# TensorE warm-up matmuls added around the MoE routing step, with their PSUM scratch columns relocated

A Trainium2 kernel in raw Bass, reviewed for correctness before it was run.

## The reference

~~~python
import jax
import jax.numpy as jnp
from jax import lax
import numpy as np
D_MODEL = 1024
BATCH = 1
SEQ = 256
DEPTH = 2
DEC_BATCH = 8
DEC_SEQ = 8
PAST_LEN = 2048
PAGE_SIZE = 128
N_META = 16
MIX_WIDTH = D_MODEL
POOL_WIDTH = MIX_WIDTH // 2
CONV_WIDTH = MIX_WIDTH - POOL_WIDTH
POOL_WINDOWS = (2, 4, 8, 16)
N_POOL_GROUPS = len(POOL_WINDOWS)
POOL_GROUP = POOL_WIDTH // N_POOL_GROUPS
POOL_BUF = max(POOL_WINDOWS) - 1
CONV_KERNEL = 31
CONV_BUF = CONV_KERNEL - 1
IN_COLS = POOL_WIDTH + 2 * CONV_WIDTH
D_FF = ((8 * D_MODEL // 3 + 255) // 256) * 256
N_EXPERTS = 8
TOP_K = 2
EXPERT_FF = 7 * D_MODEL // 2
N_DENSE = (DEPTH + 1) // 2
N_MOE = DEPTH // 2
RMS_EPS = 1e-6
LN_EPS = 1e-5
kernel_name = 'hybrid_pool_conformer_conv_decoder_step'
def _rmsnorm(x, g):
    xf = x.astype(jnp.float32)
    y = xf * lax.rsqrt(jnp.mean(xf * xf, axis=-1, keepdims=True) + RMS_EPS)
    return (y * g.astype(jnp.float32)).astype(x.dtype)
def _layernorm(x, g, b):
    xf = x.astype(jnp.float32)
    mu = jnp.mean(xf, axis=-1, keepdims=True)
    var = jnp.mean(jnp.square(xf - mu), axis=-1, keepdims=True)
    y = (xf - mu) * lax.rsqrt(var + LN_EPS)
    return (y * g.astype(jnp.float32) + b.astype(jnp.float32)).astype(x.dtype)
def _pool_mixer(u_past, u_new, start_pos, w_grp, scale):
    n_past = u_past.shape[1]
    ext = jnp.concatenate([u_past.astype(u_new.dtype), u_new], axis=1)
    length = ext.shape[1]
    cs = jnp.cumsum(ext.astype(jnp.float32), axis=1)
    cs0 = jnp.pad(cs, ((0, 0), (1, 0), (0, 0)))
    rows = jnp.arange(n_past, length)
    pos = start_pos + rows
    pooled = []
    for g, win in enumerate(POOL_WINDOWS):
        ch = slice(g * POOL_GROUP, (g + 1) * POOL_GROUP)
        lo = jnp.maximum(rows + 1 - win, 0)
        s = cs0[:, rows + 1, ch] - cs0[:, lo, ch]
        cnt = jnp.minimum(pos + 1, win).astype(jnp.float32)
        pooled.append(s / cnt[None, :, None])
    pooled = jnp.concatenate(pooled, axis=-1) - u_new.astype(jnp.float32)
    b, t, _ = u_new.shape
    pg = pooled.astype(u_new.dtype).reshape(b, t, N_POOL_GROUPS, POOL_GROUP)
    out = jnp.einsum('btgc,gcd->btgd', pg, w_grp).reshape(b, t, POOL_WIDTH) * scale
    return out, ext[:, length - POOL_BUF:]
def _conv_module(a_past, z, dw_w, dw_b, ln_g, ln_b, pw_w):
    v = z[..., :CONV_WIDTH] * jax.nn.sigmoid(z[..., CONV_WIDTH:])
    ext = jnp.concatenate([a_past.astype(v.dtype), v], axis=1)
    y = lax.conv_general_dilated(
        ext, dw_w[:, None, :].astype(v.dtype), window_strides=(1,), padding='VALID',
        dimension_numbers=('NWC', 'WIO', 'NWC'), feature_group_count=CONV_WIDTH) + dw_b
    y = jax.nn.silu(_layernorm(y, ln_g, ln_b))
    return y @ pw_w, ext[:, ext.shape[1] - CONV_BUF:]
def _swiglu(x, wg, wu, wd):
    return (jax.nn.silu(x @ wg) * (x @ wu)) @ wd
def _moe(x, router_w, wg, wu, wd):
    b, t, d = x.shape
    xf = x.reshape(b * t, d)
    logits = (xf @ router_w).astype(jnp.float32)
    top_val, top_idx = lax.top_k(logits, TOP_K)
    gates = jax.nn.softmax(top_val, axis=-1)
    combine = jnp.sum(jax.nn.one_hot(top_idx, N_EXPERTS, dtype=jnp.float32) * gates[..., None], axis=1)
    y = jnp.zeros((b * t, d), jnp.float32)
    for e in range(N_EXPERTS):
        y = y + combine[:, e:e + 1] * _swiglu(xf, wg[e], wu[e], wd[e]).astype(jnp.float32)
    return y.astype(x.dtype).reshape(b, t, d)
def _trunk(h, pool_pasts, conv_pasts, pool_start, norm1_g, w_in, pool_w, pool_scale, conv_dw_w, conv_dw_b,
           conv_ln_g, conv_ln_b, conv_pw_w, w_out, norm2_g, ffn_w_gate, ffn_w_up, ffn_w_down,
           router_w, moe_w_gate, moe_w_up, moe_w_down):
    new_pool, new_conv = [], []
    for l in range(DEPTH):
        hn = _rmsnorm(h, norm1_g[l])
        u = hn @ w_in[l]
        pool_out, pool_buf = _pool_mixer(pool_pasts[l], u[..., :POOL_WIDTH], pool_start, pool_w[l], pool_scale[l])
        conv_out, conv_buf = _conv_module(conv_pasts[l], u[..., POOL_WIDTH:], conv_dw_w[l], conv_dw_b[l],
                                          conv_ln_g[l], conv_ln_b[l], conv_pw_w[l])
        h = h + jnp.concatenate([pool_out, conv_out], axis=-1) @ w_out[l]
        hn = _rmsnorm(h, norm2_g[l])
        if l % 2 == 0:
            i = l // 2
            h = h + _swiglu(hn, ffn_w_gate[i], ffn_w_up[i], ffn_w_down[i])
        else:
            i = l // 2
            h = h + _moe(hn, router_w[i], moe_w_gate[i], moe_w_up[i], moe_w_down[i])
        new_pool.append(pool_buf)
        new_conv.append(conv_buf)
    return h, jnp.stack(new_pool), jnp.stack(new_conv)
def setup_inputs(seed: int = 0) -> dict:
    key = jax.random.key(seed)
    ks = jax.random.split(key, 24)
    f32 = jnp.float32
    def nrm(k, shape, scale):
        return jax.random.normal(k, shape, f32) * scale
    return {
        'x_prompt': nrm(ks[0], (BATCH, SEQ, D_MODEL), 1.0),
        'x_sample': nrm(ks[1], (DEC_BATCH, DEC_SEQ, D_MODEL), 1.0),
        'state_pool': nrm(ks[2], (DEPTH, DEC_BATCH, POOL_BUF, POOL_WIDTH), 1.0),
        'state_conv': nrm(ks[3], (DEPTH, DEC_BATCH, CONV_BUF, CONV_WIDTH), 0.5),
        'meta_tokens': nrm(ks[4], (N_META, D_MODEL), 1.0),
        'norm1_g': 1.0 + nrm(ks[5], (DEPTH, D_MODEL), 0.02),
        'w_in': nrm(ks[6], (DEPTH, D_MODEL, IN_COLS), D_MODEL ** -0.5),
        'pool_w': nrm(ks[7], (DEPTH, N_POOL_GROUPS, POOL_GROUP, POOL_GROUP), POOL_GROUP ** -0.5),
        'pool_scale': 1.0 + nrm(ks[8], (DEPTH, POOL_WIDTH), 0.02),
        'conv_dw_w': nrm(ks[9], (DEPTH, CONV_KERNEL, CONV_WIDTH), CONV_KERNEL ** -0.5),
        'conv_dw_b': nrm(ks[10], (DEPTH, CONV_WIDTH), 0.02),
        'conv_ln_g': 1.0 + nrm(ks[11], (DEPTH, CONV_WIDTH), 0.02),
        'conv_ln_b': nrm(ks[12], (DEPTH, CONV_WIDTH), 0.02),
        'conv_pw_w': nrm(ks[13], (DEPTH, CONV_WIDTH, CONV_WIDTH), CONV_WIDTH ** -0.5),
        'w_out': nrm(ks[14], (DEPTH, MIX_WIDTH, D_MODEL), MIX_WIDTH ** -0.5),
        'norm2_g': 1.0 + nrm(ks[15], (DEPTH, D_MODEL), 0.02),
        'ffn_w_gate': nrm(ks[16], (N_DENSE, D_MODEL, D_FF), D_MODEL ** -0.5),
        'ffn_w_up': nrm(ks[17], (N_DENSE, D_MODEL, D_FF), D_MODEL ** -0.5),
        'ffn_w_down': nrm(ks[18], (N_DENSE, D_FF, D_MODEL), D_FF ** -0.5),
        'router_w': nrm(ks[19], (N_MOE, D_MODEL, N_EXPERTS), D_MODEL ** -0.5),
        'moe_w_gate': nrm(ks[20], (N_MOE, N_EXPERTS, D_MODEL, EXPERT_FF), D_MODEL ** -0.5),
        'moe_w_up': nrm(ks[21], (N_MOE, N_EXPERTS, D_MODEL, EXPERT_FF), D_MODEL ** -0.5),
        'moe_w_down': nrm(ks[22], (N_MOE, N_EXPERTS, EXPERT_FF, D_MODEL), EXPERT_FF ** -0.5),
        'final_norm_g': 1.0 + nrm(ks[23], (D_MODEL,), 0.02),
    }
def reference(x_prompt, x_sample, state_pool, state_conv, meta_tokens, norm1_g, w_in, pool_w, pool_scale,
              conv_dw_w, conv_dw_b, conv_ln_g, conv_ln_b, conv_pw_w, w_out, norm2_g, ffn_w_gate, ffn_w_up,
              ffn_w_down, router_w, moe_w_gate, moe_w_up, moe_w_down, final_norm_g):
    weights = (norm1_g, w_in, pool_w, pool_scale, conv_dw_w, conv_dw_b, conv_ln_g, conv_ln_b, conv_pw_w,
               w_out, norm2_g, ffn_w_gate, ffn_w_up, ffn_w_down, router_w, moe_w_gate, moe_w_up, moe_w_down)
    b = x_prompt.shape[0]
    meta = jnp.broadcast_to(meta_tokens[None].astype(x_prompt.dtype), (b, N_META, D_MODEL))
    hp = jnp.concatenate([meta, x_prompt], axis=1)
    zp = jnp.zeros((DEPTH, b, 0, POOL_WIDTH), x_prompt.dtype)
    zc = jnp.zeros((DEPTH, b, CONV_BUF, CONV_WIDTH), x_prompt.dtype)
    hp, new_pool_p, new_conv_p = _trunk(hp, zp, zc, 0, *weights)
    y_prompt = _rmsnorm(hp[:, N_META:], final_norm_g)
    hs, new_pool_s, new_conv_s = _trunk(x_sample, state_pool, state_conv, PAST_LEN - POOL_BUF, *weights)
    y_sample = _rmsnorm(hs, final_norm_g)
    return (y_prompt, y_sample, new_pool_p, new_conv_p, new_pool_s, new_conv_s)
_drawn_inputs = setup_inputs
def setup_inputs(seed=0):
    import zlib
    import numpy as np
    out = dict(_drawn_inputs(seed))
    spreads = {}
    factors = {}
    for name, (base, spread) in spreads.items():
        noise = np.random.default_rng([zlib.crc32(name.encode()), seed]).standard_normal(out[name].shape)
        drawn = base * np.exp(spread * noise) if base else spread * noise
        out[name] = jnp.asarray(drawn.astype(out[name].dtype))
    for name, factor in factors.items():
        out[name] = (out[name] * factor).astype(out[name].dtype)
    return out
~~~

## The kernel before

This version passed the check below.

Parts that the change does not touch are left out, as marked.

~~~python
import math
from contextlib import ExitStack
import concourse.bass as bass
from concourse import mybir
F32 = mybir.dt.float32
F32R = mybir.dt.float32r
I32 = mybir.dt.int32
U32 = mybir.dt.uint32
ALU = mybir.AluOpType
ACT = mybir.ActivationFunctionType
AX = mybir.AxisListType
ds = bass.ds
P = 128
MM_BANKS = 6
RAW = 6
SPLIT = 3
SLOT = 2048
RSQRT_SEED = float(0x5F1FFFF9)
def hybrid_trunk(nc, x_prompt, x_sample, state_pool, state_conv, meta_tokens, norm1_g, w_in, pool_w,
                 pool_scale, conv_dw_w, conv_dw_b, conv_ln_g, conv_ln_b, conv_pw_w, w_out, norm2_g,
                 ffn_w_gate, ffn_w_up, ffn_w_down, router_w, moe_w_gate, moe_w_up, moe_w_down,
                 final_norm_g, y_prompt, y_sample, pool_p, conv_p, pool_s, conv_s):
    D = x_prompt.shape[2]
    SEQ, META = x_prompt.shape[1], meta_tokens.shape[0]
    DB, DS = x_sample.shape[0], x_sample.shape[1]
    L = w_in.shape[0]
    PW = state_pool.shape[3]
    CW = state_conv.shape[3]
    PB, CB = state_pool.shape[2], state_conv.shape[2]
    TAPS = conv_dw_w.shape[1]
    FF = ffn_w_gate.shape[2]
    NE = router_w.shape[2]
    EF = moe_w_gate.shape[3]
    KD = D // P
    TP = META + SEQ
    T = TP + DB * DS
    TT = T // 3
    KC = CW // P
    NG = PW // P
    NFT = FF // P
    WINDOWS = [2 << g for g in range(NG)]
    assert (L, KD, KC, NG, T % 3) == (2, 8, 4, 4, 0) and TT <= P
    PSEG, CSEG = PB + TP, CB + TP
    PS1, CS1 = PB + DS, CB + DS
    PEXT, CEXT = PSEG + DB * PS1, CSEG + DB * CS1
    HB = DB // 2
    WIN_ORDER = [2, 4, 3, 5, 1, 0]
    POOL_ORDER = (2, 3, 0, 1)
    PE_TILES, DVE_TILE = (0, 2, 3), 1
    Y_ORDER = (1, 0, 2, 3)
    DIAG_TAPS = SLOT // P
    VAR_AT = ((0, 1, 2), (1, 1, 5))
    WARM = (12, 10)
    PE_TAPS = (TAPS,) * len(PE_TILES)
    DIAG_PARTS = [[(0, DIAG_TAPS), (DIAG_TAPS, n)] for n in PE_TAPS]
    N_DIAG = 2 * len(PE_TILES)
    W_AT, D_AT = (0, 1, 2, 5, 6, 11), (3, 4, 7, 8, 9, 10)
    S_POOL_W, S_PW, S_OUT = 12, 13, 14
    ACT_DIAG = (0, 1, 5)
    MIX_SLOTS = 12 + N_DIAG
    DOWN_PARTS = [[6, 6, 5, 5], [6, 6, 5, 5], [8, 8, 6], [8, 8, 6]]
    FFN_BASE = MIX_SLOTS
    N_GU = 2 * (FF // 256)
    DOWN_BASE = FFN_BASE + N_GU
    MIX_BASE = [0, DOWN_BASE + sum(len(x) for x in DOWN_PARTS)]
    MOE_BASE = MIX_BASE[1] + MIX_SLOTS
    NJ = EF // 512
    ES = 6 * NJ
    assert ES % RAW == 0
    CHUNKS = NE + 6
    def gate_slot(j):
        return 0 if j == 0 else 6 * j - 2
    def up_slot(j):
        return gate_slot(j) + 2
    def down_slot(j):
        return 6 * j + 8 if j < NJ - 1 else 6 * j + 4
    def turn_slot(j):
        return gate_slot(1) if j == 0 else down_slot(j - 1)
    HALF_DONE = (5, KD - 1)
    STATE_AFTER = 3
    GROUP = {}
    def plan(*names):
        for name in names:
            GROUP[name] = len(GROUP)
    plan(*[("x", k) for k in range(KD // 2)], ("params",), *[("x", k) for k in range(KD // 2, KD)])
    for l in range(L):
        plan(*[("win", l, 2 * s + i) for s in WIN_ORDER[:2] for i in (0, 1)])
        plan(("past_pool", l), ("past_conv", l, 0), ("past_conv", l, 1))
        plan(*[("win", l, 2 * WIN_ORDER[2] + i) for i in (0, 1)], ("conv", l, PE_TILES[0]))
        plan(*[("win", l, 2 * s + i) for s in WIN_ORDER[3:5] for i in (0, 1)])
        plan(*[("conv", l, c) for c in PE_TILES[1:]])
        plan(*[("win", l, g) for g in POOL_ORDER[2:]], *[("pool", l, g) for g in POOL_ORDER[:2]])
        plan(*[("pw", l, m) for m in range(KC)], *[("pool", l, g) for g in POOL_ORDER[2:]])
        for m in range(KD):
            plan(("wout", l, m))
            if l == 1 and m == STATE_AFTER:
                plan(*[("state", l, i) for i in range(5)])
            if l == 1 and m in HALF_DONE:
                plan(*[("htok", t, HALF_DONE.index(m)) for t in range(3)])
        if l == 0:
            plan(*[("state", l, i) for i in range(5)])
            plan(*[("gu", u, i) for u in range(FF // 256) for i in range(4)])
            plan(*[("down", m) for m in range(KD)])
    N_GROUPS = len(GROUP)
    xg = nc.dram_tensor("xg", (CHUNKS * P, D), F32, kind="Internal").ap()
    obuf = nc.dram_tensor("obuf", ((CHUNKS + 1) * P, D), F32, kind="Internal").ap()
    last_row = nc.dram_tensor("last_row", (T,), F32, kind="Internal").ap()
    xg_chunks = xg.rearrange("(c p) d -> c p d", p=P)
    obuf_chunks = obuf.rearrange("(c p) d -> c p d", p=P)
    with ExitStack() as ctx:
        def sem(name):
            return ctx.enter_context(nc.semaphore(name))
        def sb(name, shape, dt=F32, at=ctx):
            return at.enter_context(nc.sbuf_tensor(name, shape, dt))
# ... lines 115 to 117 left out
        h = sb("h", [P, KD, T])
        ident = sb("ident", [P, P])
        ones = sb("ones", [P, P])
        before = sb("before", [P, P])
        iota_slot = sb("iota_slot", [P, P])
# ... lines 123 to 223 left out
        ps = ctx.enter_context(nc.psum_tensor("ps", [P, 8, 512], F32))
        SUM_BANK, TOKEN_SUMS = ps[:, 6, 0:T], ps[0:TT, 7, 0:3]
        TAP_BANK, N_TAPS = ps[:, 6, 0:L * KC * TAPS], L * KC * TAPS
        G_, U_, T_, X0, X1 = (ps[:, i, :] for i in (0, 1, 2, 5, 6))
        D_ = ps[:, 3:5, :]
        CONV_SUM = ps[:, 7, P:P + TP]
        LAST_BANKS = [ps[:, i, :] for i in (0, 1, 2, 5, 6, 7)]
# ... lines 231 to 287 left out
        PIECES = token_pieces()
        SRC = {"meta": meta_tokens, "prompt": x_prompt[0], "sample": x_sample.rearrange("a b d -> (a b) d")}
        DST = {"prompt": y_prompt[0], "sample": y_sample.rearrange("a b d -> (a b) d")}
# ... lines 291 to 303 left out
        SUMS = {name: i for i, name in enumerate(
# ... lines 305 to 330 left out
        SLOTS = dense_slots()
# ... lines 332 to 341 left out
        M_ORDER = (*POOL_ORDER[:2], *range(NG, KD), *POOL_ORDER[2:])
        DIAG = {MIX_BASE[l] + D_AT[k]: (l, k) for l in range(L) for k in range(N_DIAG)}
# ... lines 344 to 371 left out
        DENSE_USED, W_BASE = dense_used()
        PASS_USED = [None] * ES
# ... lines 374 to 377 left out
        W_PASS = PASS_USED.count(None)
        N_W = 0
# ... lines 380 to 391 left out
        def split_hi_dense(act, n):
            r, hi, lo = parts(n, slot_size(n))
            if is_diag(n):
# ... lines 395 to 402 left out
                for j in range(taps):
                    at = (l * KC + c) * TAPS + a + j
                    if k in ACT_DIAG:
                        nc.scalar.activation(hi[:, j * P:(j + 1) * P], ident[:], ACT.Copy,
                                             scale=tap_hi[:, at:at + 1].bitcast(F32)).then_inc(diag_hi_act, 1)
                    nc.scalar.activation(lo[:, j * P:(j + 1) * P], ident[:], ACT.Copy, scale=tap_lo[:, at:at + 1]
                                         ).then_inc(diag_lo_done, 1)
                return
# ... lines 411 to 414 left out
        def split_lo_dense(dve, n):
            r, hi, lo = parts(n, slot_size(n))
            if is_diag(n):
# ... lines 418 to 420 left out
                if k not in ACT_DIAG:
# ... lines 422 to 424 left out
                    nc.vector.tensor_tensor(
                        hi.rearrange("p (k n) -> p k n", k=taps), ident[:].unsqueeze(1).broadcast_to([P, taps, P]),
                        tap_hi[:, at:at + taps].bitcast(F32).unsqueeze(2).broadcast_to([P, taps, P]), ALU.mult
                    ).then_inc(diag_hi_dve, 1)
# ... lines 429 to 443 left out
        def _(sp):
# ... lines 445 to 449 left out
            for n, (src, nk, ncol) in enumerate(SLOTS):
# ... lines 451 to 462 left out
                if FFN_BASE + RAW <= n <= FFN_BASE + RAW + CHUNKS:
                    c = n - FFN_BASE - RAW
                    for dst in ([xg_chunks[c]] if c < CHUNKS else []) + [obuf_chunks[c]]:
                        sp.dma_start(dst.rearrange("p (k n) -> p k n", k=KD),
                                     ones[:].unsqueeze(1).broadcast_to([P, KD, P])).then_inc(filled, 16)
            def load_expert(p, e):
                for j in range(NJ):
# ... lines 470 to 513 left out
        def _(pool):
            step = [0]
            def link(ins):
                step[0] += 1
                ins.then_inc(pool_step, 1)
                pool.wait_ge(pool_step, step[0])
            link(nc.gpsimd.memset(ident[:], 0.0))
            link(nc.gpsimd.affine_select(out=ident[:], in_=ident[:], compare_op=ALU.not_equal, fill=1.0,
                                         base=0, pattern=[[-1, P]], channel_multiplier=1))
            link(nc.gpsimd.memset(ones[:], 1.0))
            nc.gpsimd.sem_inc(consts, 1)
            link(nc.gpsimd.memset(before[:], 0.0))
            link(nc.gpsimd.affine_select(out=before[:], in_=before[:], compare_op=ALU.is_ge, fill=1.0,
                                         base=0, pattern=[[-1, P]], channel_multiplier=1))
            link(nc.gpsimd.iota(iota_slot[:], pattern=[[1, P]], base=0, channel_multiplier=0,
                                allow_small_or_imprecise_dtypes=True))
            link(nc.gpsimd.iota(iota_e[:], pattern=[[1, NE]], base=0, channel_multiplier=0,
                                allow_small_or_imprecise_dtypes=True))
            for t in range(16):
                link(nc.gpsimd.memset(inv_cnt[:, t:t + 1], 1.0 / (t + 1)))
# ... lines 534 to 601 left out
            link(nc.gpsimd.iota(extra_base[:], pattern=[[-P, NE]], base=P * (NE - 1), channel_multiplier=0,
                                allow_small_or_imprecise_dtypes=True))
            link(nc.gpsimd.memset(earlier_e[:], 1.0))
            link(nc.gpsimd.affine_select(out=earlier_e[:], in_=earlier_e[:], compare_op=ALU.is_ge, fill=0.0,
# ... lines 606 to 655 left out
            link(nc.gpsimd.iota(slot_id[:], pattern=[[0, 1]], base=0, channel_multiplier=1,
                                allow_small_or_imprecise_dtypes=True))
            pool.wait_ge(last_sent, 16)
            pool.dma_start(last_bc, last_row.rearrange("(a t) -> a t", a=1).broadcast_to([P, T])).then_inc(last_landed, 16)
# ... lines 660 to 672 left out
        FU = FF // 256
        LOOPS = FU // 3
        GU0 = GROUP[("gu", 0, 0)]
        def gu_bank(uu, x):
            return ps[:, (GU0 + 4 * uu + x) % MM_BANKS, 0:T]
        def split_hi_gu(act, i, s):
            r, hi, _ = parts(FFN_BASE + s)
# ... lines 680 to 687 left out
        def _(act):
# ... lines 689 to 702 left out
            def mixer_layer(l):
# ... lines 704 to 715 left out
                def past_rows():
                    act.wait_ge(evac, GROUP[("past_pool", l)])
                    act.wait_ge(mm_done, GROUP[("past_pool", l)] + 1)
                    nc.scalar.activation(
                        pool_ext[:, :, PSEG:PEXT].rearrange("p g (b t) -> p g b t", b=DB)[:, :, :, 0:PB],
                        ps[:, GROUP[("past_pool", l)] % MM_BANKS, 0:NG * DB * PB].rearrange(
                            "p (g b t) -> p g b t", g=NG, b=DB), ACT.Copy).then_inc(evac, 1)
                    for i in (0, 1):
                        act.wait_ge(mm_done, GROUP[("past_conv", l, i)] + 1)
                        nc.scalar.activation(
                            conv_ext[:, 2 * i:2 * i + 2, CSEG:CEXT].rearrange("p g (b t) -> p g b t", b=DB)[:, :, :, 0:CB],
                            ps[:, GROUP[("past_conv", l, i)] % MM_BANKS, 0:2 * DB * CB].rearrange(
                                "p (g b t) -> p g b t", g=2, b=DB), ACT.Copy).then_inc(evac, 1)
                def conv_with_bias(c):
                    act.wait_ge(evac, GROUP[("conv", l, c)])
                    act.wait_ge(mm_done, GROUP[("conv", l, c)] + 1)
                    nc.scalar.activation(y[:, c, 0:TP], ps[:, GROUP[("conv", l, c)] % MM_BANKS, 0:TP], ACT.Identity,
                                         bias=col(l, DWB, c)).then_inc(y_prompt_ready, 1)
                    act.wait_ge(y_prompt_ready, len(PE_TILES) * l + PE_TILES.index(c) + 1)
# ... lines 735 to 757 left out
                def m_high(name, k, scale):
                    act.wait_ge(mm_done, GROUP[name] + 1)
                    nc.scalar.activation(m_hi[:, k, :], ps[:, GROUP[name] % MM_BANKS, 0:T], ACT.Copy, scale=scale
                                         ).then_inc(m_hi_done, 1)
                split_to(b + D_AT[5])
# ... lines 763 to 797 left out
            for k in range(KD // 2, KD):
                act.wait_ge(evac, GROUP[("x", k)])
                act.wait_ge(mm_done, GROUP[("x", k)] + 1)
                nc.scalar.activation(h[:, k, :], ps[:, GROUP[("x", k)] % MM_BANKS, 0:T], ACT.Copy).then_inc(evac, 1)
            x_hi_parts(0, 0, NG1, range(KD // 2))
            act.wait_ge(landed[0], 16)
# ... lines 804 to 839 left out
            for t in range(3):
                act.wait_ge(mm_done, GROUP[("htok", t, 1)] + 1)
                nc.scalar.activation(yt[:, t, 512:1024], ps[0:TT, GROUP[("htok", t, 1)] % MM_BANKS, :], ACT.Copy
                                     ).then_inc(evac, 1)
            token_squares(og[:, 0], [(t, 1) for t in range(3)], lambda t, i: act.wait_ge(evac, GROUP[("htok", t, 1)] + 1), hn_sq)
# ... lines 845 to 859 left out
            def expert_pass(p):
                def after(i):
# ... lines 862 to 871 left out
                    if i == 0:
                        out_copy(p)
                nc.scalar.activation(table_load[:], ones[0:1, 0:1], ACT.Silu)
                for i in range(ES):
                    split_hi_pass(act, p, i)
# ... lines 877 to 898 left out
        def _(dve):
# ... lines 900 to 905 left out
            def bank(name):
                return ps[:, GROUP[name] % MM_BANKS, :]
            def made(name):
                dve.wait_ge(mm_done, GROUP[name] + 1)
# ... lines 910 to 924 left out
            def rstd_by_token(name, n, eps):
# ... lines 926 to 933 left out
                nc.vector.tensor_tensor(spread_in.rearrange("p (t n) -> p t n", t=3),
                                        ident[0:TT, 0:TT].unsqueeze(1).broadcast_to([TT, 3, TT]),
                                        nt[0:TT, :, 1:2].broadcast_to([TT, 3, TT]), ALU.mult
                                        ).then_inc(factors_done, 1)
# ... lines 938 to 964 left out
            def mixer_layer(l):
# ... lines 966 to 975 left out
                def conv_samples(c):
# ... lines 977 to 980 left out
                    for i in (0, 1):
                        past = samples(conv_ext[:, c, CSEG:CEXT])[:, HB * i:HB * (i + 1), :]
                        windows = bass.AP(past.tensor, past.offset, [*past.ap[0:2], [1, DS], [1, TAPS]])
                        link(nc.vector.tensor_tensor(prod_s, windows, taps, ALU.mult))
                        out = y[:, c, TP + HB * DS * i:TP + HB * DS * (i + 1)]
# ... lines 986 to 1199 left out
            dve.wait_ge(logits_done, 1)
            lg = ps[0:TT, 6, 0:3 * NE].rearrange("p (t e) -> p t e", t=3)
            for t in range(3):
                nc.vector.max(out=top[:, t, :], in_=lg[:, t, :]).then_inc(top_done, 1)
# ... lines 1204 to 1226 left out
            dve.wait_ge(ranks_done, 1)
            link(nc.vector.scalar_tensor_tensor(pos0[:], ps[0:TT, 7, 0:3 * NE].rearrange("p (t e) -> p t e", t=3)[:, :, 0],
                                                1.0, hot[:, 0:3, 0], ALU.add, ALU.mult))
            link(nc.vector.tensor_scalar(pos0[:], pos0[:], -1.0, None, ALU.add))
# ... lines 1231 to 1238 left out
            for s in (e_silu, e_f, t_done, ft_lo_done):
                dve.sem_inc(s, 1)
            pick_expert(rank, ps[0:TT, 7, 0:3 * NE].rearrange("p (t e) -> p t e", t=3).unsqueeze(2)
                        .broadcast_to([TT, 3, 2, NE]))
            link(nc.vector.tensor_copy(cnt[:], ps[:, 7, 3 * NE:4 * NE]))
            link(nc.vector.tensor_scalar(extra[:], cnt[:], float(P), None, ALU.is_gt))
            link(nc.vector.scalar_tensor_tensor(extra[:], cnt[:], float(2 * P), extra[:], ALU.is_gt, ALU.add))
# ... lines 1246 to 1322 left out
                add_gathered(1, t, early_gate)
            dve.wait_ge(y_added, 6)
            for i in (0, 1):
                for t in range(3):
                    dve.wait_ge(last_done, 3 * i + t + 1)
                    cols = yt[:, t, 512 * i:512 * (i + 1)]
                    nc.vector.scalar_tensor_tensor(cols, LAST_BANKS[3 * i + t][0:TT, :], out_gate[:, 1, t:t + 1], cols,
                                                   ALU.mult, ALU.add).then_inc(y_added, 1)
            dve.wait_ge(fin_sq, 6)
            link(nc.vector.scalar_tensor_tensor(nt[0:TT, :, 0], nt[0:TT, :, 3], 1e-6 * D, nt[0:TT, :, 2], ALU.add, ALU.add))
            rsqrt(nt[0:TT, :, 0], nt[0:TT, :, 1], nt[0:TT, :, 2], nt[0:TT, :, 3], math.sqrt(D))
            for t in range(3):
                for i in (0, 1):
                    cols = slice(512 * i, 512 * (i + 1))
                    nc.vector.scalar_tensor_tensor(yt[:, t, cols], yt[:, t, cols], nt[0:TT, t, 1:2], gb[:, 1, cols],
                                                   ALU.mult, ALU.mult).then_inc(fin_out, 1)
        @block.tensor
        def _(pe):
            def bank(name):
                return ps[:, GROUP[name] % MM_BANKS, :]
            def group(name):
                q = GROUP[name]
                if q >= MM_BANKS:
                    pe.wait_ge(evac, q - MM_BANKS + 1)
                return ps[:, q % MM_BANKS, :]
            def mm3(out, a_hi, a_lo, b_hi, b_lo, start, stop):
                nc.tensor.matmul(out, a_hi, b_hi, start=start, stop=False)
                nc.tensor.matmul(out, a_hi, b_lo, start=False, stop=False)
                return nc.tensor.matmul(out, a_lo, b_hi, start=False, stop=stop)
            def dense_slot(n, ncol):
                size = slot_size(n)
                _, hi, lo = parts(n, size)
                return (x.rearrange("p (k n) -> p k n", n=ncol) for x in (hi, lo))
            def sums(name, rhs, ready, count):
                i = SUMS[name]
                if i:
                    pe.wait_ge(sums_read, i)
                for c, x in enumerate(rhs):
                    pe.wait_ge(ready, count(c))
                    ins = nc.tensor.matmul(SUM_BANK, ones[:], x, start=(c == 0), stop=(c == len(rhs) - 1))
                ins.then_inc(sums_done, 1)
            def token_sums(name, x, ready, count):
                if SUMS[name]:
                    pe.wait_ge(sums_read, SUMS[name])
                pe.wait_ge(ready, count)
                for t in range(3):
                    ins = nc.tensor.matmul(TOKEN_SUMS[:, t:t + 1], x[:, TT * t:TT * (t + 1)], ones[:, 0:1],
                                           start=True, stop=True)
                ins.then_inc(sums_done, 1)
            def spread(name, n):
                pe.wait_ge(sums_read, SUMS[name])
                pe.wait_ge(factors_done, n)
                nc.tensor.matmul(SUM_BANK, ones[0:TT, :], spread_in, start=True, stop=True).then_inc(sums_done, 1)
            def keep_busy(n):
                for _ in range(n):
                    nc.tensor.matmul(ps[:, 7, 0:P], ident[:], ones[:], start=True, stop=True)
            pe.wait_ge(consts, 1)
            keep_busy(WARM[0])
            pe.wait_ge(x_first, 16 * (len(PIECES) - 2))
            pe.wait_ge(x_landed, 32)
            for k in range(KD):
                if k == KD // 2:
                    pe.wait_ge(par_landed, 16 * 6)
                    out = group(("params",))
                    nc.tensor.transpose(out[:, 0:64], par_rows[:], ident[0:64, 0:64]).then_inc(mm_done, 1)
                out = group(("x", k))
                for t in range(3):
                    ins = nc.tensor.transpose(out[:, TT * t:TT * (t + 1)], x_tok[:, t, P * k:P * (k + 1)], ident[0:TT, 0:TT])
                ins.then_inc(mm_done, 1)
            keep_busy(WARM[1])
            def project(name_of, n, i, ncol, k_ready, between=None):
                out = group(name_of)
                hi, lo = dense_slot(n, ncol)
                nk = slot_size(n) // ncol
                for k in range(nk):
                    if k_ready:
                        k_ready(k)
                    if between:
                        between(k)
                    cols = slice(P * i, P * (i + 1))
                    ins = mm3(out[:, 0:T], hi[:, k, cols], lo[:, k, cols], x_hi[:, k, :], x_lo[:, k, :],
                              k == 0, k == nk - 1)
                ins.then_inc(mm_done, 1)
            def split_ready(n):
                pe.wait_ge(lo_done, n + 1)
            def turn_states(l):
                pe.wait_ge(packed, l + 1)
                srcs = [lambda g: z[:, g, 0:DB * PB],
                        lambda g: y[:, g, 0:HB * CB],
                        lambda g: y[:, g, HB * CB:DB * CB],
                        lambda g: pool_ext[:, g, PSEG - PB:PSEG],
                        lambda g: conv_ext[:, g, CSEG - CB:CSEG]]
                for i, (_, rows) in enumerate(state_dsts(l)):
                    out = group(("state", l, i))
                    for g in range(NG):
                        ins = nc.tensor.transpose(out[0:rows, P * g:P * (g + 1)], srcs[i](g), ident[:])
                    ins.then_inc(mm_done, 1)
            def mixer_layer(l):
                b = MIX_BASE[l]
                def w_in_slot(s, halves=(0, 1), between=None):
                    n = b + W_AT[s]
                    split_ready(n)
                    for i in halves:
                        ready = (lambda k: pe.wait_ge(x_lo_done, KD * 2 * l + k + 1)) if s == 0 and i == 0 else None
                        project(("win", l, 2 * WIN_ORDER[s] + i), n, i, 256, ready, between)
                if l == 0:
                    outs = [group(("win", 0, 2 * WIN_ORDER[0] + i)) for i in (0, 1)]
                    hi, lo = dense_slot(0, 256)
                    for q in (0, 1):
                        if q:
                            split_ready(0)
# ... lines 1434 to 1444 left out
                    for o in range(L * KC):
                        ins = nc.tensor.transpose(TAP_BANK[:, TAPS * o:TAPS * (o + 1)],
                                                  dw_rows[:, o // KC, P * (o % KC):P * (o % KC + 1)],
                                                  ident[0:TAPS, 0:TAPS])
                    ins.then_inc(taps_turned, 1)
                else:
# ... lines 1451 to 1459 left out
                for g in range(NG):
                    ins = nc.tensor.transpose(out[:, n_rows * g:n_rows * (g + 1)], state_io[:, 0, P * g:P * (g + 1)],
                                              ident[0:n_rows, 0:n_rows])
                ins.then_inc(mm_done, 1)
                for i in (0, 1):
                    out = group(("past_conv", l, i))
                    for c in (0, 1):
                        for hb in (0, 1):
                            at = n_rows * (2 * c + hb)
                            ins = nc.tensor.transpose(out[:, at:at + n_rows],
                                                      state_io[:, 1 + hb, P * (2 * i + c):P * (2 * i + c + 1)],
                                                      ident[0:n_rows, 0:n_rows])
                    ins.then_inc(mm_done, 1)
                w_in_slot(2)
                def mean_of(c):
                    pe.wait_ge(y_ready, KC * l + Y_ORDER.index(c) + 1)
                    if c in PE_TILES:
                        pe.wait_ge(y_prompt_ready, len(PE_TILES) * l + PE_TILES.index(c) + 1)
                    return nc.tensor.matmul(SUM_BANK, ones[:], y[:, c, :], start=(c == Y_ORDER[0]), stop=(c == Y_ORDER[-1]))
                hi_taps = [sum(z - a for k, (a, z) in enumerate(sum(DIAG_PARTS, [])) if k in ACT_DIAG) * l]
                hi_slots = [(N_DIAG - len(ACT_DIAG)) * l]
# ... lines 1481 to 1502 left out
                def pool_map(g):
# ... lines 1504 to 1506 left out
                    x = pooled_at(g)
                    mm3(out[:, 0:T], hi[:, g, :], lo[:, g, :], x[0], x[1], True, True).then_inc(mm_done, 1)
                pe.wait_ge(sums_read, SUMS[("mean", l)])
                for c in Y_ORDER:
                    ins = mean_of(c)
                ins.then_inc(sums_done, 1)
                def square_sums():
                    pe.wait_ge(sums_read, SUMS[("var", l)])
                    for c in range(KC):
                        pe.wait_ge(ln_sq, KC * l + c + 1)
                        for t in range(3):
                            ins = nc.tensor.matmul(TOKEN_SUMS[:, t:t + 1], z[:, c, TT * t:TT * (t + 1)], ones[:, 0:1],
                                                   start=(c == 0 and t == 0), stop=(c == KC - 1 and t == 2))
                    ins.then_inc(sums_done, 1)
# ... lines 1521 to 1548 left out
                def logits(k):
# ... lines 1550 to 1553 left out
                    for t in range(3):
                        ins = nc.tensor.matmul(ps[0:TT, 6, NE * t:NE * (t + 1)], h[:, k, TT * t:TT * (t + 1)],
                                               rwg[:, k, :], start=(k == 0 and t == 0), stop=(k == KD - 1 and t == 2))
                    return ins
                for s in range(4):
# ... lines 1559 to 1573 left out
                    if l == 1 and m == KD - 1:
                        logits(KD - 2)
                        logits(KD - 1).then_inc(logits_done, 1)
                    if l == 1 and m == STATE_AFTER:
                        turn_states(1)
                    if l == 1 and m in HALF_DONE:
                        i = HALF_DONE.index(m)
                        for t in range(3):
                            out = group(("htok", t, i))
                            for k in range(4):
                                ins = nc.tensor.transpose(out[0:TT, P * k:P * (k + 1)],
                                                          h[:, 4 * i + k, TT * t:TT * (t + 1)], ident[:])
                            ins.then_inc(mm_done, 1)
                if l == 0:
                    turn_states(0)
            mixer_layer(0)
            sums(("norm", 1), [sqs], sq_ready, lambda c: 1)
            pe.wait_ge(x_lo_done, KD * 2)
            def gate_up(i, uu):
                u = i * 3 + uu
                for s in (0, 1):
                    pe.wait_ge(lo_done, u * 2 + (FFN_BASE + s + 1))
                    hi, lo = dense_slot(FFN_BASE + 2 * uu + s, 256)
                    for x in (0, 1):
                        pe.wait_ge(evac, u * 4 + (GU0 + 2 * s + x - MM_BANKS + 1))
                        for k in range(KD):
                            cols = slice(P * x, P * (x + 1))
                            ins = mm3(gu_bank(uu, 2 * s + x), hi[:, k, cols], lo[:, k, cols], x_hi[:, k, :], x_lo[:, k, :],
                                      k == 0, k == KD - 1)
                        ins.then_inc(mm_done, 1)
            with pe.Fori(0, LOOPS) as i:
                for uu in range(3):
                    gate_up(i, uu)
            for uu in range(FU - 3 * LOOPS):
                gate_up(LOOPS, uu)
            n = DOWN_BASE
            for c, ks in enumerate(DOWN_PARTS):
                outs = [group(("down", 2 * c + i)) for i in (0, 1)]
                k0 = 0
                for part, nk in enumerate(ks):
                    split_ready(n)
                    hi, lo = dense_slot(n, 256)
                    pe.wait_ge(f_lo_done, min(k0 + nk, NFT))
                    for i in (0, 1):
                        for k in range(nk):
                            cols = slice(P * i, P * (i + 1))
                            ins = mm3(outs[i][:, 0:T], hi[:, k, cols], lo[:, k, cols], f_hi[:, k0 + k, :], f_lo[:, k0 + k, :],
                                      k0 + k == 0, k0 + k == NFT - 1)
                        if part == len(ks) - 1:
                            ins.then_inc(mm_done, 1)
                    if part < len(ks) - 1:
                        ins.then_inc(w_used, 1)
                    k0 += nk
                    n += 1
            mixer_layer(1)
            pe.wait_ge(hot_done, 2)
            flat = hot[:].rearrange("p t e -> p (t e)")
            nc.tensor.matmul(ps[:, 7, 0:4 * NE], before[0:TT, :], flat, start=True, stop=False)
            for t in range(3):
                ins = nc.tensor.matmul(ps[:, 7, NE * (t + 1):4 * NE].rearrange("p (u e) -> p u e", e=NE), ones[0:TT, :],
                                       hot[:, t, :].unsqueeze(1).broadcast_to([TT, 3 - t, NE]), start=False, stop=t == 2)
            ins.then_inc(ranks_done, 1)
            pe.wait_ge(hn_done, 6)
            pe.wait_ge(sel_ready, 3)
            for half, out in enumerate((X0, X1)):
                for m in range(4):
                    at = P * (4 * half + m)
                    for t in range(3):
                        ins = nc.tensor.matmul(out[:, P * m:P * (m + 1)], hn[:, t, at:at + P], sel[:, t, :],
                                               start=t == 0, stop=t == 2)
                ins.then_inc(gather_done, 1)
            def gather(p, half):
                for m in range(4 * half, 4 * half + 4):
                    ins = nc.tensor.transpose((X0, X1)[half][:, P * (m % 4):P * (m % 4 + 1)], xs[:, P * m:P * (m + 1)],
                                              ident[:])
                ins.then_inc(gather_done, 1)
            def expert_pass(p):
                def turn(j):
                    pe.wait_ge(e_f, p * NJ + (j + 2))
                    pe.wait_ge(ft_lo_done, p * NJ + (j + 1))
                    for k in range(4):
                        ins = nc.tensor.transpose(T_[:, P * k:P * (k + 1)], act_f[:, P * k:P * (k + 1)], ident[:])
                    ins.then_inc(t_done, 1)
                def hidden(j, slot0, out, done):
                    for half in (0, 1):
                        i = slot0 + half
                        pe.wait_ge(lo_done, p * ES + (MOE_BASE + i + 1))
                        if slot0 == gate_slot(0):
                            pe.wait_ge(xg_lo_done, p * 2 + (half + 1))
                        _, hi, lo = (x.rearrange("p (k n) -> p k n", k=4) for x in parts(MOE_BASE + i))
                        for k in range(4):
                            kk = 4 * half + k
                            ins = mm3(out, xg_hi[:, kk, :], xg_lo[:, kk, :], hi[:, k, :], lo[:, k, :], kk == 0, kk == 7)
                        ins.then_inc(done if half else w_used, 1)
                        if i == turn_slot(0):
                            turn(0)
                def down(j):
                    pe.wait_ge(ft_lo_done, p * NJ + (j + 2))
                    if j == 0:
                        pe.wait_ge(o_done, p * 2 + 2)
                    for half in (0, 1):
                        i = down_slot(j) + half
                        pe.wait_ge(lo_done, p * ES + (MOE_BASE + i + 1))
                        _, hi, lo = (x.rearrange("p (k n) -> p k n", k=2) for x in parts(MOE_BASE + i))
                        last = j == NJ - 1 and half
                        for k, d in ([(k, d) for d in (0, 1) for k in (0, 1)] if last else
                                     [(k, d) for k in (0, 1) for d in (0, 1)]):
                            cols = slice(512 * d, 512 * (d + 1))
                            kk = 2 * half + k
                            ins = mm3(D_[:, d, :], ft_hi[:, j % 2, kk, :], ft_lo[:, j % 2, kk, :], hi[:, k, cols], lo[:, k, cols],
                                      j == 0 and kk == 0, j == NJ - 1 and kk == 3)
                            if last and (k, d) == (1, 0):
                                ins.then_inc(d_half, 1)
                        ins.then_inc(d_done if j == NJ - 1 and half else w_used, 1)
                        if j < NJ - 1 and half == 0:
                            turn(j + 1)
                for j in range(NJ):
                    c = p * NJ + j
# ... lines 1692 to 1711 left out
            for i in (0, 1):
                pe.wait_ge(o_lo_done, i + 1)
                for t in range(3):
                    out = LAST_BANKS[3 * i + t][0:TT, :]
                    cols = slice(512 * i, 512 * (i + 1))
                    nc.tensor.matmul(out, sel_t[:, TT * t:TT * (t + 1)], o_hi[:, cols], start=True, stop=False)
                    nc.tensor.matmul(out, sel_t[:, TT * t:TT * (t + 1)], o_lo[:, cols], start=False, stop=True
                                     ).then_inc(last_done, 1)
_INS = ['x_prompt', 'x_sample', 'state_pool', 'state_conv', 'meta_tokens', 'norm1_g', 'w_in', 'pool_w', 'pool_scale',
        'conv_dw_w', 'conv_dw_b', 'conv_ln_g', 'conv_ln_b', 'conv_pw_w', 'w_out', 'norm2_g', 'ffn_w_gate', 'ffn_w_up',
        'ffn_w_down', 'router_w', 'moe_w_gate', 'moe_w_up', 'moe_w_down', 'final_norm_g']
def kernel(**inputs):
# ... lines 1724 to 1729 left out
    for name in _INS:
        a = _np.ascontiguousarray(inputs[name])
        arrays[f"in_{name}_dram"] = a
        args.append(nc.dram_tensor(f"in_{name}_dram", a.shape, _mybir.dt.from_np(a.dtype), kind="ExternalInput").ap())
# ... lines 1734 to 1738 left out
    for i, shape in enumerate(outs):
        args.append(nc.dram_tensor(f"out_{i}_dram", tuple(shape), _mybir.dt.float32, kind="ExternalOutput").ap())
# ... lines 1741 to 1744 left out
~~~

## The change

TensorE sits idle after the second mixer layer while VectorE picks the top experts, and again after the rank matmuls while VectorE turns ranks into slots. The change fills both gaps with dummy matmuls, six before the `hot_done` wait and eighteen after `ranks_done`, so that the clock gate stays open for the gather and expert passes. The dummy output moves from columns 0:128 to columns 128:256 of bank 7, so the ranks and counts in columns 0:32 keep their values.

~~~diff
--- before.py
+++ after.py
@@ -49,9 +49,9 @@
     PE_TILES, DVE_TILE = (0, 2, 3), 1
     Y_ORDER = (1, 0, 2, 3)
     DIAG_TAPS = SLOT // P
     VAR_AT = ((0, 1, 2), (1, 1, 5))
-    WARM = (12, 10)
+    WARM = (12, 10, 6, 18)
     PE_TAPS = (TAPS,) * len(PE_TILES)
     DIAG_PARTS = [[(0, DIAG_TAPS), (DIAG_TAPS, n)] for n in PE_TAPS]
     N_DIAG = 2 * len(PE_TILES)
     W_AT, D_AT = (0, 1, 2, 5, 6, 11), (3, 4, 7, 8, 9, 10)
@@ -1374,9 +1374,9 @@
                 pe.wait_ge(factors_done, n)
                 nc.tensor.matmul(SUM_BANK, ones[0:TT, :], spread_in, start=True, stop=True).then_inc(sums_done, 1)
             def keep_busy(n):
                 for _ in range(n):
-                    nc.tensor.matmul(ps[:, 7, 0:P], ident[:], ones[:], start=True, stop=True)
+                    nc.tensor.matmul(ps[:, 7, P:2 * P], ident[:], ones[:], start=True, stop=True)
             pe.wait_ge(consts, 1)
             keep_busy(WARM[0])
             pe.wait_ge(x_first, 16 * (len(PIECES) - 2))
             pe.wait_ge(x_landed, 32)
@@ -1625,15 +1625,17 @@
                         ins.then_inc(w_used, 1)
                     k0 += nk
                     n += 1
             mixer_layer(1)
+            keep_busy(WARM[2])
             pe.wait_ge(hot_done, 2)
             flat = hot[:].rearrange("p t e -> p (t e)")
             nc.tensor.matmul(ps[:, 7, 0:4 * NE], before[0:TT, :], flat, start=True, stop=False)
             for t in range(3):
                 ins = nc.tensor.matmul(ps[:, 7, NE * (t + 1):4 * NE].rearrange("p (u e) -> p u e", e=NE), ones[0:TT, :],
                                        hot[:, t, :].unsqueeze(1).broadcast_to([TT, 3 - t, NE]), start=False, stop=t == 2)
             ins.then_inc(ranks_done, 1)
+            keep_busy(WARM[3])
             pe.wait_ge(hn_done, 6)
             pe.wait_ge(sel_ready, 3)
             for half, out in enumerate((X0, X1)):
                 for m in range(4):
~~~

## The check

The check is the build for the chip, then a run in the instruction-level simulator with its race detector on. The run must end, and the outputs must be finite and agree with the reference within bounds. The ways it can end:

A. it passes
B. a data race: two accesses to the same memory (SBUF, PSUM or DRAM) that nothing orders, a PSUM bank conflict among them
C. a semaphore race: a wait that different increments can meet, or an increment or clear that is not ordered with a wait and can change what the wait sees
D. deadlock or hang: instructions wait on each other for ever, whether the build finds the cycle, the simulator stops, or the run times out
E. NaN or inf turns up in an output or on the way
F. wrong values: finite, but they differ from the reference by more than the check allows
G. a read of memory that was never written or still holds another tile's data, or an access out of bounds
H. the build refuses the kernel: no space, an operand or instruction that the hardware rules do not allow, or a check of the builder such as low-precision accumulation
I. the chip stops the program with an error

## The review, before the run

The change adds no semaphore and no new operand. It adds PE writes to PSUM bank 7 and moves the existing ones, so the question is who else uses bank 7, and when.

**Sizes.** T = 16 + 256 + 64 = 336, TT = 112, TP = 272 and NE = 8. In bank 7, `TOKEN_SUMS` is columns 0:3, ranks and counts are columns 0:32, and `CONV_SUM` is columns 128:400. `LAST_BANKS[5]` is the whole bank. The new dummy output is columns 128:256 on all 128 partitions.

**WARM[0], WARM[1].** These now overlap `CONV_SUM`. The layer 0 convolution should need projections that PE issues later in its own order and signals through `mm_done`. VectorE's first `CONV_SUM` write should therefore come after them. The writing lines are not shown, so a small doubt stays.

**WARM[2].**
- The earlier VectorE use of `CONV_SUM` in layer 1 precedes `y_ready`, and PE waits for that in `mean_of`.
- The variance sums in `TOKEN_SUMS` are read before `factors_done`, and `spread` waits for that.
- While these six matmuls run, VectorE reads logits in bank 6 (`lg = ps[0:TT, 6, ...]`) and ScalarE reads the `htok` banks, which lie in 0 to 5.
- The rank group then opens with its own `start=True`. This place looks safe.

**WARM[3].** This deserves the least trust.
- The last rank matmul does `ins.then_inc(ranks_done, 1)`, and PE goes straight into eighteen matmuls on `ps[:, 7, P:2 * P]`.
- The same increment releases VectorE from `dve.wait_ge(ranks_done, 1)`. VectorE then reads `ps[0:TT, 7, 0:3 * NE]` into `pos0`. It reads the bank again in `pick_expert(rank, ps[0:TT, 7, 0:3 * NE]...)` and in `tensor_copy(cnt[:], ps[:, 7, 3 * NE:4 * NE])`.
- No wait separates the PE writes from those reads. PE's next waits, `hn_done` and `sel_ready`, come after `keep_busy(WARM[3])`.
- The overlap is the purpose of the edit. PE was idle here because VectorE was working from bank 7. Eighteen matmuls of 128 fp32 columns last far longer than the semaphore hand-off.

The byte ranges are disjoint (128:256 against 0:32), so the ranks are not overwritten. The Trainium skill's PSUM page says that does not help. A TensorE write and a VectorE access to one bank in the same 32-partition quadrant collide even at disjoint columns, and must be guarded by bank and quadrant. VectorE reads partitions 0 to 111 and later 0 to 127; PE writes all 128, so all four quadrants are shared.

The visible remainder of the kernel hands PSUM over by whole banks: `evac` by group, `d_half` after bank 3 while PE continues in bank 4, and `ft_lo_done` before the next write of `T_`. No visible part writes a bank from PE while another engine reads it.

**Written bits.** Each dummy `start=True` clears the bits of bank 7, not its data. The rank group is already closed, so nothing accumulates on it later. `token_sums` already reads columns whose bits a later `start=True` cleared.

**Semaphores.** `keep_busy` increments nothing, so all counts stand. Both new calls end without a wait, so no cycle can form.

**Build and numerics.** `ident` and `ones` are the same F32 operands as before. The 128-column output fits one bank, and `WARM` now has four entries for indices 0 to 3. The dummy product is never read.

**Later use of bank 7.** `LAST_BANKS[5]` is written by PE much later, in program order after the dummies.

The remaining way to pass is a detector that compares byte ranges only and not banks.

Chances: A 0.27, B 0.66, C 0.01, D 0.01, E 0.01, F 0.02, G 0.01, H 0.01, I 0.00.

Forecast: B

## The result

The version failed with a data race.

~~~text
PsumBankConflict: PSUM bank conflict (core 0): DVE READ(ps) and the earlier PE WRITE(ps) both use PSUM bank 7, partitions 0-31, and nothing orders them: the earlier instruction is PE instruction #3457 and engine DVE is only synchronized with PE instructions through #3439. Two engines may not access one 2048-byte PSUM bank within the same 32-partition quadrant at the same time, reads included and whether or not their bytes overlap (here partitions 0-127 on PE and 0-111 on DVE): the bank is one single-ported RAM per partition and the hardware does not arbitrate. On trn2 the NEFF runs to completion and NRT reports TRAINIUM_NC_ERROR_TYPE_PSUM_COLLISION (NRT_EXEC_COMPLETED_WITH_ERR, code 1004), a colliding read can return corrupted data and a colliding Activation or DVE write is mostly dropped; measured for every pairing of a PE write, an Activation read or write and a DVE read or write in one block, clean across quadrants and across banks. Order the two with a semaphore wait, or put them on different banks. (neuron-cc's scheduler fences such pairs, in a pass concourse does not run; Tile serializes the accesses to each PSUM bank.)
Prior Instruction I-7849 :  PE Matmult out=[dt.float32@ps_set+3712:[[4096, 128], [1, 128]]] in=[dt.float32@ones_set:[[128, 128], [1, 128]], dt.float32@ident_set:[[128, 128], [1, 128]]] start_tensor_calc=True stop_tensor_calc=True tile_size=(128, 128) tile_position=(0, 0) 
Current Instruction I-3936 : DVE TensorScalarPtr wait:S[ranks_done]>=1 out=[dt.float32@pos0_set:[[3, 112], [1, 3]]] in=[dt.float32@ps_set+3584:[[4096, 112], [8, 3]], 1, dt.float32@hot_set:[[32, 112], [8, 3]]] op0=AluOpType.add reverse0=False op1=AluOpType.mult reverse1=False apply_transpose=False is_tensor_scalar_addr=False is_scalar_tensor_tensor=True is_tensor_tensor_scan=False negate_second_output=False  update:S[dve_step]++1
~~~

## The repair

A later version passed the same check. Against the failing version:

~~~diff
--- before.py
+++ after.py
@@ -96,18 +96,19 @@
             if l == 1 and m == STATE_AFTER:
                 plan(*[("state", l, i) for i in range(5)])
             if l == 1 and m in HALF_DONE:
                 plan(*[("htok", t, HALF_DONE.index(m)) for t in range(3)])
         if l == 0:
             plan(*[("state", l, i) for i in range(5)])
             plan(*[("gu", u, i) for u in range(FF // 256) for i in range(4)])
             plan(*[("down", m) for m in range(KD)])
     N_GROUPS = len(GROUP)
+    FREE_BANK = next(i % MM_BANKS for i in range(N_GROUPS, N_GROUPS + 3) if i % MM_BANKS not in (3, 4))
     xg = nc.dram_tensor("xg", (CHUNKS * P, D), F32, kind="Internal").ap()
     obuf = nc.dram_tensor("obuf", ((CHUNKS + 1) * P, D), F32, kind="Internal").ap()
     last_row = nc.dram_tensor("last_row", (T,), F32, kind="Internal").ap()
     xg_chunks = xg.rearrange("(c p) d -> c p d", p=P)
     obuf_chunks = obuf.rearrange("(c p) d -> c p d", p=P)
     with ExitStack() as ctx:
         def sem(name):
             return ctx.enter_context(nc.semaphore(name))
         def sb(name, shape, dt=F32, at=ctx):
@@ -1367,21 +1368,21 @@
                 pe.wait_ge(ready, count)
                 for t in range(3):
                     ins = nc.tensor.matmul(TOKEN_SUMS[:, t:t + 1], x[:, TT * t:TT * (t + 1)], ones[:, 0:1],
                                            start=True, stop=True)
                 ins.then_inc(sums_done, 1)
             def spread(name, n):
                 pe.wait_ge(sums_read, SUMS[name])
                 pe.wait_ge(factors_done, n)
                 nc.tensor.matmul(SUM_BANK, ones[0:TT, :], spread_in, start=True, stop=True).then_inc(sums_done, 1)
-            def keep_busy(n):
+            def keep_busy(n, at=7):
                 for _ in range(n):
-                    nc.tensor.matmul(ps[:, 7, P:2 * P], ident[:], ones[:], start=True, stop=True)
+                    nc.tensor.matmul(ps[:, at, 0:P], ident[:], ones[:], start=True, stop=True)
             pe.wait_ge(consts, 1)
             keep_busy(WARM[0])
             pe.wait_ge(x_first, 16 * (len(PIECES) - 2))
             pe.wait_ge(x_landed, 32)
             for k in range(KD):
                 if k == KD // 2:
                     pe.wait_ge(par_landed, 16 * 6)
                     out = group(("params",))
                     nc.tensor.transpose(out[:, 0:64], par_rows[:], ident[0:64, 0:64]).then_inc(mm_done, 1)
@@ -1620,27 +1621,27 @@
                             ins = mm3(outs[i][:, 0:T], hi[:, k, cols], lo[:, k, cols], f_hi[:, k0 + k, :], f_lo[:, k0 + k, :],
                                       k0 + k == 0, k0 + k == NFT - 1)
                         if part == len(ks) - 1:
                             ins.then_inc(mm_done, 1)
                     if part < len(ks) - 1:
                         ins.then_inc(w_used, 1)
                     k0 += nk
                     n += 1
             mixer_layer(1)
-            keep_busy(WARM[2])
+            keep_busy(WARM[2], FREE_BANK)
             pe.wait_ge(hot_done, 2)
             flat = hot[:].rearrange("p t e -> p (t e)")
             nc.tensor.matmul(ps[:, 7, 0:4 * NE], before[0:TT, :], flat, start=True, stop=False)
             for t in range(3):
                 ins = nc.tensor.matmul(ps[:, 7, NE * (t + 1):4 * NE].rearrange("p (u e) -> p u e", e=NE), ones[0:TT, :],
                                        hot[:, t, :].unsqueeze(1).broadcast_to([TT, 3 - t, NE]), start=False, stop=t == 2)
             ins.then_inc(ranks_done, 1)
-            keep_busy(WARM[3])
+            keep_busy(WARM[3], FREE_BANK)
             pe.wait_ge(hn_done, 6)
             pe.wait_ge(sel_ready, 3)
             for half, out in enumerate((X0, X1)):
                 for m in range(4):
                     at = P * (4 * half + m)
                     for t in range(3):
                         ins = nc.tensor.matmul(out[:, P * m:P * (m + 1)], hn[:, t, at:at + P], sel[:, t, :],
                                                start=t == 0, stop=t == 2)
                 ins.then_inc(gather_done, 1)
~~~

## Which parts matter

Each of these was run through the same check:

- only the part of the repair at lines 105 to 105 (from `xg = nc.dram_tensor("xg", (CHUNKS * P, D), F32, kind="Internal").ap()`) of the failing version: failed with a data race, as before
- only the part of the repair at lines 1376 to 1378 (from `def keep_busy(n):`) of the failing version: failed with a data race, as before
- the repair without its part at lines 1629 to 1629 (from `keep_busy(WARM[2])`) of the failing version: passed the check
- the repair without its part at lines 1637 to 1637 (from `keep_busy(WARM[3])`) of the failing version: failed with a data race, as before

## Why

**The fault.** The last rank matmul ends with `ins.then_inc(ranks_done, 1)`, and the next line on TensorE is the new `keep_busy(WARM[3])`. That call issues eighteen matmuls into `ps[:, 7, P:2 * P]`. The same increment releases `dve.wait_ge(ranks_done, 1)`, after which VectorE reads `ps[0:TT, 7, 0:3 * NE]` into `pos0`. TensorE's next waits, `hn_done` and `sel_ready`, stand after the eighteen matmuls, so nothing orders them with the read.

The message fits this line by line.
- The PE output starts at `ps_set+3712`. A bank is 512 fp32 columns, and 3712 = 7·512 + 128, which is the dummy scratch.
- The VectorE input starts at `ps_set+3584` = 7·512, which is the ranks. The instruction carries `wait:S[ranks_done]>=1` and writes `pos0_set`.
- VectorE is synchronized through PE #3439 and the conflicting write is #3457. The gap is 18, the value of `WARM[3]`. This matches #3439 as the matmul that carries `ranks_done` and #3457 as the last dummy.

Columns 128:256 and 0:24 share no byte. The move keeps the ranks from being overwritten, but the rule is per bank and 32-partition quadrant. The partitions 0-127 and 0-111 share all four quadrants.

**The repair.** `keep_busy` takes a bank, and the call after `ranks_done` passes `FREE_BANK`. With the reference's shapes the plan holds 9 + 91 + 45 = 145 groups, and 145 % 6 = 1, so the dummies go to bank 1. Its last group in the plan is number 139, `("htok", 2, 0)`. The last three groups, 142 to 144, lie in banks 4, 5 and 0. TensorE can still work during VectorE's read, but in another bank. The conflict itself is gone, so this is a cure.

The runs divide the repair as follows.
- Without line 1637 (`keep_busy(WARM[3])`) the race stays, so that line is necessary.
- Line 105 alone only defines `FREE_BANK`, and the run fails as before.
- Lines 1376 to 1378 alone leave every call at bank 7, and the run fails as before. They and line 105 serve line 1637, which uses both.
- Without line 1629 (`keep_busy(WARM[2])`) the check passes. Those six matmuls precede the rank matmuls, so the `ranks_done` wait already covers them. Moving them has nothing to do with the fault.

**Not settled.**
- The repair also returns the scratch to columns 0:128. In the runs that keep `WARM[3]` in bank 7 under the repaired `keep_busy`, the dummies would cover the rank columns as well. Those runs therefore do not isolate the disjoint-column case; the original failure does.
- The printed message names one conflict. Whether the later reads of bank 7, `pick_expert(rank, ...)` and `tensor_copy(cnt[:], ...)`, would also be flagged is not shown.
- The wait that orders bank 1's last reader before the dummies is not in the printed lines. The passing run is the evidence for it.
- A fixed bank number in place of `FREE_BANK`, or holding the dummies behind VectorE's reads, was not run.

## On a chip

It would threaten the result on a chip too. The Trainium skill's PSUM page reports that a TensorE write overlapping a VectorE access in one bank and quadrant raises `PSUM_COLLISION` even at disjoint columns: the run ends with status 1004, and a colliding read mostly returns wrong data, less so for a small footprint. Here that data would be expert ranks; this kernel was not run on a chip.

## The review in hindsight

The review forecast B and named the instruction pair in the message. The deciding step was to follow both successors of one increment, TensorE's `keep_busy(WARM[3])` and VectorE's read behind `dve.wait_ge(ranks_done, 1)`. It then refused the disjoint columns as a defence, because the guard goes by bank and quadrant.

Its judgement of `WARM[2]`, "This place looks safe", is borne out as to bank 7 by the repair passing without line 1629, though there the six matmuls write columns 0:128.

One small flaw is the 0.27 left on A for "a detector that compares byte ranges only". The check lists a PSUM bank conflict under ending B, and the rule on bank conflicts is documented as independent of the bytes touched. The doubt about `WARM[0]` and `WARM[1]` against `CONV_SUM` was reasonable; the tool reported no conflict there.

## What to carry to other kernels

When filler matmuls are added to keep TensorE busy, list each read or write of the scratch bank by another engine that no wait orders before the first filler matmul or after the last; a later wait on TensorE alone does not hold back the other engine. Separate columns of one PSUM bank keep the filler from overwriting the data but do not make the access safe: TensorE and VectorE need different banks, different quadrants, or a semaphore between them. Work placed directly after the matmul that signals a consumer can run at the same time as that consumer, so without a further wait it must not touch the quadrants of the bank just handed over.
